# Modulated RMSNorm, SSD and LRU mixer, then product-key expert layer

A Trainium2 kernel in Tile, and a series of changes to it. Each change is traced through the code, then its result is given.

SyncE streams weight pieces into four `raw` slots. ScalarE and VectorE split each piece into a high and a low float32r half in four `hl` slots, and TensorE multiplies three of the half products into PSUM banks allotted by `bank(n)`. The first phase projects 73 tiles through the SSD and LRU branches while VectorE accumulates the remaining modulation vectors; the second phase picks top-16 keys and runs the expert blocks as `U` and `V` slots listed in `prog`. Side work waits in `bg` and `bg2` as pairs of a TensorE part and an elementwise part: `bg_pay` or `bg_pop` traces the first part, and the next `mid()` traces the second. The framework derives semaphore waits from tile accesses, and a tile's slot is free again once all of its accessors have finished.

## The inputs

The reference program's inputs, by name, type and shape:

~~~text
x: float32 [1, 256, 2048]
c: float32 [1, 2048]
w_ada: float32 [1, 2048, 12288]
b_ada: float32 [1, 12288]
norm1_g: float32 [1, 2048]
w_in: float32 [1, 2048, 9248]
lru_conv_w: float32 [1, 4, 2048]
lru_conv_b: float32 [1, 2048]
lru_w_a: float32 [1, 16, 128, 128]
lru_b_a: float32 [1, 16, 128]
lru_w_i: float32 [1, 16, 128, 128]
lru_b_i: float32 [1, 16, 128]
lru_lambda: float32 [1, 2048]
ssd_conv_w: float32 [1, 4, 3072]
ssd_conv_b: float32 [1, 3072]
ssd_dt_bias: float32 [1, 32]
ssd_a_log: float32 [1, 32]
ssd_d: float32 [1, 32]
ssd_norm_g: float32 [1, 2048]
w_out: float32 [1, 4096, 2048]
norm2_g: float32 [1, 2048]
peer_w_q: float32 [1, 2048, 2048]
peer_sub_keys: float32 [1, 8, 2, 128, 128]
peer_u: float32 [1, 16384, 2048]
peer_v: float32 [1, 16384, 2048]
final_norm_g: float32 [2048]
~~~

## The kernel

This version passes the check below. Parts that the changes do not touch are left out, as marked.

~~~python
import math
from contextlib import ExitStack
import concourse.bass as bass
import concourse.tile as tile
from concourse import mybir
from concourse._compat import with_exitstack
FT = mybir.dt.float32
FR = mybir.dt.float32r
F16 = mybir.dt.float16
F8 = mybir.dt.float8e4
U32 = mybir.dt.uint32
I32 = mybir.dt.int32
AF = mybir.ActivationFunctionType
OP = mybir.AluOpType
AX = mybir.AxisListType
T = 256
D = 2048
KD = D // 128
EPS = 1e-6
NE = 73
JB = 16
NB = 128 // JB
NRAW = 4
NHL = 4
ADA_IN = 1.25
ADA_OUT = 0.7
GSCALE = 4096.0
COLS = {}
# ... lines 29 to 34 left out
NCOL = _off
@with_exitstack
def hybrid_kernel(ctx, tc, xT, cols, w_ada, w_in, lru_w, w_out, w_q, keys, u_t, v_t, fng, out):
# ... lines 38 to 40 left out
    const = ctx.enter_context(tc.tile_pool(name="const", bufs=1))
    psum = ctx.enter_context(tc.tile_pool(name="psum", bufs=1, space=bass.MemoryType.PSUM))
    wp = ctx.enter_context(tc.tile_pool(name="wp", bufs=1))
    keep = ctx.enter_context(tc.tile_pool(name="keep", bufs=1))
    def bank(n):
        return psum.tile([128, 512], FT, name=f"b{n}")
    def bc(ap, *shape):
        return ap.to_broadcast(list(shape))
    cc = const.tile([128, NCOL], FT, name="cc")
    sp.dma_start(cc, cols)
    def col(name, i=0, n=1):
        o, w = COLS[name]
        return cc[:, o + i:o + i + n]
    ident = const.tile([128, 128], FT, name="ident")
    mask = const.tile([128, 128], FT, name="mask")
    ones = const.tile([128, 128], FT, name="ones")
    epsc = const.tile([128, 1], FT, name="epsc")
# ... lines 58 to 61 left out
    pool.affine_select(mask, ones, pattern=[[1, 128]], compare_op=OP.is_ge, fill=0.0,
                       base=0, channel_multiplier=-1)
    items = []
    half_in = [(e, h) for e in [72] + sum(([64 + g, 68 + g] + [48 + 4 * g + i for i in range(4)]
               + [32 + 4 * g + i for i in range(4)] for g in range(4)), [])
# ... lines 67 to 69 left out
    for e, h in half_in:
        items.append(w_in[e][:, h * 1024:(h + 1) * 1024])
    korder = list(range(16, 32)) + list(range(16))
    for h in range(2):
        for k in korder:
            items.append(w_out[k * 128:(k + 1) * 128, h * 1024:(h + 1) * 1024])
    q_order = [(0, 0), (1, 0), (0, 1), (1, 1)] + [(e, h) for e in range(2, 16) for h in range(2)]
    for e, h in q_order:
        items.append(w_q[e][:, h * 1024:(h + 1) * 1024])
    prog = [("U", j) for j in range(3 * JB)]
    prog += [("V", 0, h, j) for h in range(2) for j in range(JB)]
    for k in range(3, NB):
        for i in range(JB):
            prog.append(("U", k * JB + i))
            for r in range(2):
                h, j = divmod(2 * i + r, JB)
                prog.append(("V", k - 2, h, j))
    for b in (NB - 2, NB - 1):
        prog += [("V", b, h, j) for h in range(2) for j in range(JB)]
    for op in prog:
        if op[0] == "U":
            for h in range(2):
                items.append(u_t[op[1]][:, h * 1024:(h + 1) * 1024])
        else:
            items.append(v_t[op[1] * JB + op[3]][:, op[2] * 1024:(op[2] + 1) * 1024])
    st = {"dma": 0, "split": 0, "use": 0}
    raws, hls, los = {}, {}, []
    def issue_dma():
        n = st["dma"]
        if n < len(items):
            raws[n] = wp.tile([128, 1024], FT, name="raw", bufs=NRAW)
            sp.dma_start(raws[n], items[n])
            st["dma"] += 1
    def issue_split():
        n = st["split"]
        if n < len(items):
            r = raws.pop(n)
            t = wp.tile([128, 2, 1024], FR, name="hl", bufs=NHL)
            act.activation(t[:, 0], r, AF.Copy)
            hls[n] = t
            st["split"] += 1
            los.append((t, r))
        issue_lo(1 if n < len(items) else 0)
    def issue_lo(keep):
        while len(los) > keep:
            t, r = los.pop(0)
            dve.tensor_sub(t[:, 1], r, t[:, 0].bitcast(FT))
            issue_dma()
    def take():
        n = st["use"]
        st["use"] += 1
        return hls.pop(n)
    bg, bg2, later, credit = [], [], [], [0.0]
    def mid():
        fs = later[:]
        later.clear()
        for f in fs:
            f()
    def bg_pop():
        for q in (bg, bg2):
            if q:
                pf, ef, _ = q.pop(0)
                if pf:
                    pf()
                if ef:
                    later.append(ef)
    def bg_pay(c):
        credit[0] = min(credit[0] + c, 6.0)
        first = True
        while bg and bg[0][2] <= credit[0] and (first or not bg[0][0]):
            credit[0] -= bg[0][2]
            bg_pop()
            first = False
    def bg_flush():
        while bg or bg2 or later:
            bg_pop()
            mid()
    def softplus(o, x, t):
        ops = [lambda: dve.scalar_tensor_tensor(t[0], x, -1.0, x, op0=OP.mult, op1=OP.max),
# ... lines 149 to 154 left out
        for d in (11, 9, 7, 5, 3, 1):
            ops.append(lambda: dve.tensor_mul(t[2], t[2], t[1]))
            ops.append(lambda d=d: dve.tensor_scalar(t[2], t[2], 2.0 / d, None, op0=OP.add))
        ops.append(lambda: dve.tensor_mul(t[2], t[2], t[0]))
        ops.append(lambda: dve.scalar_tensor_tensor(o, x, 0.0, t[2], op0=OP.max, op1=OP.add))
        return ops
    cact = const.tile([128, 16], FT, name="cact")
    act.activation(cact, col("c", 0, 16), AF.Silu)
    lsp = const.tile([128, 16], FT, name="lsp")
    lspn = const.tile([128, 16], FT, name="lspn")
    tq = const.tile([128, 5, 16], FT, name="tq")
    nega = const.tile([128, 1], FT, name="nega")
    act.activation(nega, col("alog"), AF.Exp)
    dve.tensor_scalar(nega, nega, -1.0, None, op0=OP.mult)
    mod = const.tile([128, 6, 16], FT, name="mod")
    mixs = ExitStack()
    mix = mixs.enter_context(tc.tile_pool(name="mix", bufs=1))
    ar = {}
    n_a = 32
    def ada_load(n):
        q, r = divmod(n, 8)
        sec, c4 = divmod(r, 4)
        ar[n] = wp.tile([128, 4, 512], FT, name="hl", bufs=NHL)
        o = (1 - sec) * D + q * 512
        sp.dma_start(ar[n], w_ada[c4 * 512:(c4 + 1) * 512, o:o + 512].rearrange("(k p) d -> p k d", p=128))
    for n in range(NHL):
        ada_load(n)
    xx = mix.tile([128, 2, 16, 256], FT, name="xx", tag="Y1")
    for h in range(2):
        sp.dma_start(xx[:, 0, h * 8:(h + 1) * 8, :], xT[:, h * 8:(h + 1) * 8, :])
    for q in range(4):
        act.activation(xx[:, 1, 4 * q:4 * q + 4, :], xx[:, 0, 4 * q:4 * q + 4, :], AF.Square)
    p_ss = bank(6)
    for k in range(16):
        pe.matmul(p_ss[:, :256], ones, xx[:, 1, k, :], start=(k == 0), stop=(k == 15))
    rstd1 = mix.tile([128, 256], FT, name="rstd1", tag="rs")
    act.activation(rstd1, p_ss[:, :256], AF.Sqrt, scale=1.0 / D, bias=epsc)
    hT = keep.tile([128, 16, 2, 256], FR, name="H")
    for n in range(n_a):
        q, r = divmod(n, 8)
        sec, c4 = divmod(r, 4)
        w = ar.pop(n)
        if c4 == 0:
            aa = mix.tile([128, 2, 512], FT, name="aa", bufs=2, tag="aa")
        for i in range(4):
            a, cs = aa[:, i % 2], cact[:, 4 * c4 + i:4 * c4 + i + 1]
            if c4 == 0 and i < 2:
                dve.tensor_scalar(a, w[:, i], cs, None, op0=OP.mult)
            else:
                dve.scalar_tensor_tensor(a, w[:, i], cs, a, op0=OP.mult, op1=OP.add)
        if n + NHL < n_a:
            ada_load(n + NHL)
        else:
            issue_dma()
        if n == 4:
# ... lines 210 to 213 left out
        if c4 == 0:
            mid()
        if c4 == 3:
            p = bank(7)
            for i in range(4):
                for u in range(2):
                    pe.matmul(p[:, i:i + 1], aa[:, u, i * 128:(i + 1) * 128], ones[:, 0:1],
                              start=(u == 0), stop=(u == 1))
            def fin(p=p, q=q, sec=sec):
                q4 = slice(4 * q, 4 * q + 4)
                dve.tensor_add(mod[:, sec, q4], p[:, :4], col("b_ada", 16 * sec + 4 * q, 4))
# ... lines 225 to 232 left out
                for k in range(4 * q, 4 * q + 4):
                    dve.tensor_sub(hT[:, k, 1, :], xx[:, 0, k, :], hT[:, k, 0, :].bitcast(FT))
            later.append(fin)
    mid()
    for _ in range(NHL):
        issue_split()
    adq = [(s, h, k) for s in (2, 3, 4, 5) for h in range(2) for k in range(16)]
    ada = {"dma": 0, "use": 0, "acc": None, "bank": 6}
    adr = {}
    def ada_dma():
        n = ada["dma"]
        if n < len(adq):
            s, h, k = adq[n]
            adr[n] = mix.tile([128, 1024], FT, name="adr", bufs=3)
            o = {2: 2, 3: 4, 4: 3, 5: 5}[s] * D + h * 1024
            sp.dma_start(adr[n], w_ada[k * 128:(k + 1) * 128, o:o + 1024])
            ada["dma"] += 1
    pedue = []
    def pe_due(slot):
        while pedue and pedue[0][0] <= slot:
            pedue.pop(0)[1]()
    def ada_step(slot):
        u = ada["use"]
        if u >= len(adq):
            return
        if u == 0:
            for _ in range(3):
                ada_dma()
        s, h, k = adq[u]
        w = adr.pop(u)
        if k == 0:
            ada["acc"] = mix.tile([128, 1024], FT, name="adacc", bufs=2)
            dve.tensor_scalar(ada["acc"], w, cact[:, 0:1], None, op0=OP.mult)
        else:
            a = ada["acc"]
            dve.scalar_tensor_tensor(a, w, cact[:, k:k + 1], a, op0=OP.mult, op1=OP.add)
        ada["use"] += 1
        ada_dma()
        if k == 15:
            a = ada["acc"]
            def fin():
                p = bank(ada["bank"])
                for i in range(8):
                    pe.matmul(p[:, i:i + 1], a[:, i * 128:(i + 1) * 128], ones[:, 0:1], start=True, stop=True)
                later.append(lambda: dve.tensor_add(mod[:, s, 8 * h:8 * h + 8], p[:, :8],
                                                    col("b_ada", 16 * s + 8 * h, 8)))
            pedue.append((slot + 2, fin))
    adt = [0.0]
    def ada_tick(rate, slot):
        adt[0] += rate
        while adt[0] >= 1.0:
            adt[0] -= 1.0
            ada_step(slot)
    y_ssd = None
    y_lru = {}
    L = [f"L{i}" for i in range(8)]
    def conv(o, ps, wname, wi, bcol):
        w = [col(wname, wi * 4 + i) for i in range(4)]
        act.activation(o, ps, AF.Identity, scale=w[3], bias=bcol)
        for d in (1, 2, 3):
            dve.scalar_tensor_tensor(o[:, d:], ps[:, :T - d], w[3 - d], o[:, d:], op0=OP.mult, op1=OP.add)
    def split_to(hi, lo, src):
        act.activation(hi, src, AF.Copy)
        dve.tensor_sub(lo, src, hi.bitcast(FT))
    S = {}
    def dt_evac(ps):
        t1 = mix.tile([128, 4, 256], FT, name="dtt1", tag=L[0])
        t2 = mix.tile([128, 4, 256], FT, name="dtt2", tag=L[1])
        acs = mix.tile([128, 256], FT, name="acs")
# ... lines 302 to 304 left out
        def part(k):
            def go():
                for f in ops[7 * k:7 * k + 7]:
                    f()
            return go
# ... lines 310 to 318 left out
        def cols_pe():
            S["pc"] = bank(6)[:, :160].rearrange("p (a b) -> p a b", a=5)
            for i, src in enumerate((acs[:32, :128], acs[:32, 128:], o[:32, :128], o[:32, 128:],
                                     t2[:32, 2, :128])):
                pe.transpose(S["pc"][:, i, :], src, ident[:32, :32])
        def cols_ew():
            S["cols"] = mix.tile([128, 5, 32], FT, name="scols")
            act.activation(S["cols"], S["pc"], AF.Copy)
        bg.extend([(None, part(0), 0), (None, part(1), 0), (None, lambda: (part(2)(), scan()), 0),
                   (None, None, 0), (cols_pe, cols_ew, 0)])
    def lam_ops():
# ... lines 330 to 342 left out
    def ssd_steps(g):
        h0 = 8 * g
        xs, zs, B, C = S["xs"], S["zs"], S["B"], S["C"]
        M, CE, R, Y, Z = {}, {}, {}, {}, {}
        def a_pe():
            for c in range(2):
                Z["a", c] = b = bank(6 + c)
                for i in range(4):
                    pe.transpose(b[:, i * 128:(i + 1) * 128], xs[i][:, c * 128:(c + 1) * 128], ident)
        def a_ew():
            cl = S["cols"]
            Z["xdt"] = mix.tile([128, 2, 512], FT, name="xdt", tag=L[2])
            Z["xs"] = mix.tile([128, 2, 512], FT, name="xdest", tag=L[4])
            for o, c, k in ((Z["xs"][:, 0], 0, 4), (Z["xdt"][:, 0], 0, 2), (Z["xdt"][:, 1], 1, 3)):
                dve.tensor_tensor(o.rearrange("p (h q) -> p h q", h=8),
                                  Z["a", c].rearrange("p (h q) -> p h q", h=8),
                                  bc(cl[:, k, h0:h0 + 8][:, :, None], 128, 8, 64), op=OP.mult)
        def b_pe():
            Z["b6"], Z["b7"] = bank(6), bank(7)
            pe.transpose(Z["b6"][:, :128], B[:, :128], ident)
            for c in range(2):
                s = slice(c * 128, (c + 1) * 128)
                pe.matmul(Z["b7"][:, s], B[:, s], C[:, s], start=True, stop=True)
        def b_ew():
            Z["t"] = t = mix.tile([128, 3, 128], FT, name="cbt", tag=L[5])
            act.activation(t[:, 2], Z["b6"][:, :128], AF.Copy)
            dve.tensor_tensor(t[:, 0:2], Z["b7"][:, :256].rearrange("p (c l) -> p c l", c=2),
                              bc(mask[:, None, :], 128, 2, 128), op=OP.mult)
        def st_pe():
            Z["st"] = bank(6)
            pe.matmul(Z["st"], Z["t"][:, 2], Z["xs"][:, 0], start=True, stop=True)
        def st_ew():
            act.activation(Z["xs"][:, 1], Z["st"], AF.Copy)
        def r_pe(m):
            R[m] = bank(3 + m % 2)
            for hh in range(2):
                h = h0 + 2 * m + hh
                pe.matmul(R[m][:, hh * 256:(hh + 1) * 256], bc(ident[:, h:h + 1], 128, 128), S["acs"],
                          start=True, stop=True)
        def r_ew(m):
            cl = S["cols"]
            rv = R[m].rearrange("p (h c l) -> p h c l", h=2, c=2)
            if m % 2 == 0:
                Z["D"] = mix.tile([128, 2, 512], FT, name="Dm", tag="aa", bufs=2)
# ... lines 387 to 391 left out
            ee = mix.tile([128, 2, 128], FT, name="Ee", bufs=2, tag="ri")
# ... lines 393 to 395 left out
        def m_ew(m):
            dve.tensor_tensor(M[m], M[m], bc(Z["t"][:, None, 0:2], 128, 2, 2, 128), op=OP.mult)
            pool.tensor_tensor(CE[m], CE[m], bc(C[:, None, 128:], 128, 2, 128), op=OP.mult)
        def y_pe(m):
            Y[m] = b = bank(5 + 2 * (m % 2))
            for hh in range(2):
                q = slice(hh * 64, hh * 64 + 64)
# ... lines 403 to 406 left out
        def y_ew(m):
            if m == 0:
                Z["y"] = mix.tile([128, 4, 256], FT, name="yv", tag=L[0])
                Z["sq"] = mix.tile([128, 4, 256], FT, name="sqv", tag=L[1])
# ... lines 411 to 414 left out
        def h_pe():
            Z["h"] = bank(6)
            for m in range(4):
                pe.matmul(Z["h"][:, :256], ones, Z["sq"][:, m], start=(m == 0), stop=(m == 3))
        def h_ew():
            Z["rs"] = rs = mix.tile([128, 256], FT, name="rstd", tag="rs")
            act.activation(rs, Z["h"][:, :256], AF.Sqrt, scale=1.0 / 512, bias=epsc)
            dve.reciprocal(rs, rs)
# ... lines 423 to 432 left out
        def seq(*fs):
            def go():
                for f in fs:
                    if isinstance(f, tuple):
                        f[0](f[1])
                    else:
                        f()
            return go
        bg.extend([(a_pe, a_ew, 0),
                   (seq(b_pe, (r_pe, 0)), seq(b_ew, (r_ew, 0)), 0),
                   (seq(st_pe, (r_pe, 1)), seq((m_ew, 0), st_ew, (r_ew, 1)), 0),
# ... lines 444 to 448 left out
    LR = {"w": {}}
    def lru_gates(b, i):
        h = 4 * b + i
        xc = LR["xc"][:, i]
        Z = {}
        def g_pe():
            w = LR["w"].pop(h)
            Z["p"] = p = bank(3 + i % 2)
            for s in range(2):
                pe.matmul(p[:, s * 256:(s + 1) * 256], w[:, s], xc, start=True, stop=True)
            lru_w_load()
        def g_ew():
            if i == 0:
                LR.update(a=keep.tile([128, 4, 256], FT, name="X0"),
                          m=keep.tile([128, 4, 256], FT, name="X1"),
                          gx=keep.tile([128, 4, 256], FT, name="X2"))
            r, gx, p = LR["a"][:, i], LR["gx"][:, i], Z["p"]
            act.activation(r, p[:, :256], AF.Sigmoid, bias=col("lba", h))
            act.activation(gx, p[:, 256:], AF.Sigmoid, bias=col("lbi", h))
            act.activation(LR["m"][:, i], r, AF.Tanh, scale=lsp[:, h:h + 1])
            pool.tensor_tensor(gx, gx, xc, op=OP.mult)
        return g_pe, g_ew, 0
    def lru_scan(b):
        def s1():
            LR["h"] = hh = keep.tile([128, 4, 256], FT, name="X3")
# ... lines 474 to 480 left out
        def s2():
            for i in range(4):
                dve.tensor_tensor_scan(LR["h"][:, i], LR["a"][:, i], LR["gx"][:, i], 0.0,
                                       op0=OP.mult, op1=OP.add)
        return [(None, s1, 0), (None, s2, 0)]
    def lru_out(b):
        t = LR["gg"]
        def o1():
            act.activation(t, t, AF.Gelu_apprx_tanh)
            pool.tensor_tensor(t, t, LR["h"], op=OP.mult)
        def o2():
            for q in range(2):
                n = 2 * b + q
                y_lru[n] = mix.tile([128, 2, 2, 256], FR, name="ylru", tag=L[n])
                act.activation(y_lru[n][:, :, 0], t[:, 2 * q:2 * q + 2], AF.Copy)
            for q in range(2):
                y = y_lru[2 * b + q]
                dve.tensor_sub(y[:, :, 1], t[:, 2 * q:2 * q + 2], y[:, :, 0].bitcast(FT))
        return [(None, o1, 0), (None, o2, 0)]
    nw = 0
    def lru_w_load():
        nonlocal nw
        if nw < 16:
            t = mix.tile([128, 2, 128], FT, name="wai", bufs=2)
            sp.dma_start(t, lru_w[nw])
            LR["w"][nw] = t
            nw += 1
    def evac(e, ps):
        nonlocal y_ssd
        if e == 72:
            y_ssd = mix.tile([128, 16, 2, 256], FR, name="yssd", tag="Y1")
            dt_evac(ps)
            bg2.extend([(None, None, 0)] * 12 + lam_ops())
        elif e >= 48:
            if 64 <= e < 68:
                S["B"] = o = mix.tile([128, 256], FT, name="Bt", tag=L[6])
            elif e >= 68:
                S["C"] = o = mix.tile([128, 256], FT, name="Ct", tag=L[7])
            else:
                i = (e - 48) % 4
                if i == 0:
                    t = mix.tile([128, 4, 256], FT, name="xst", tag="xs")
                    S["xs"] = [t[:, k] for k in range(4)]
                o = S["xs"][i]
            conv(o, ps, "scw", e - 48, col("scb", e - 48))
            act.activation(o, o, AF.Silu)
            if 48 <= e < 64 and (e - 48) % 4 == 3:
                t = mix.tile([128, 4, 256], FT, name="zst", tag="zs")
                S["zs"] = [t[:, k] for k in range(4)]
                ssd_steps((e - 48) // 4)
        elif e >= 32:
            act.activation(S["zs"][(e - 32) % 4], ps, AF.Silu)
        elif e >= 16:
            b, i = divmod(e - 16, 4)
            if i == 0:
                LR["xc"] = mix.tile([128, 4, 256], FT, name="xct", tag="aa", bufs=2)
            conv(LR["xc"][:, i], ps, "lcw", e - 16, col("lcb", e - 16))
            bg2.append(lru_gates(b, i))
            if i == 3:
                bg2.extend(lru_scan(b))
        else:
            b, i = divmod(e, 4)
            if i == 0:
                LR["gg"] = mix.tile([128, 4, 256], FT, name="ggt", tag="zs")
            act.activation(LR["gg"][:, i], ps, AF.Copy)
            if i == 3:
                bg2.extend(lru_out(b))
    slot = 0
    for e in etiles:
        ps = bank(slot % 3)[:, :256]
        for h in range(2):
            w = take()
# ... lines 553 to 556 left out
                pe.matmul(ps, wh, hT[:, k, 0, :], start=(k == 0), stop=False)
                pe.matmul(ps, wh, hT[:, k, 1, :], start=False, stop=False)
                pe.matmul(ps, wl, hT[:, k, 0, :], start=False, stop=(k == 15))
            issue_split()
            if h == 0:
                mid()
                if slot > 0:
                    ada_tick(ADA_IN, slot)
        if e == 16:
            for _ in range(2):
                lru_w_load()
        bg_pop()
        ada["bank"] = (slot + 2) % 3
        pe_due(slot)
        later.append(lambda e=e, ps=ps: evac(e, ps))
        slot += 1
    x2 = {}
    def x_load(i):
        x2[i] = keep.tile([128, 4, 256], FT, name=f"X{i}")
        sp.dma_start(x2[i], xT[:, 4 * i:4 * i + 4, :])
    ssq = mix.tile([128, 256], FT, name="ssq", tag="acs")
    x2d = ctx.enter_context(tc.tile_pool(name="x2d", bufs=1, space=bass.MemoryType.DRAM)).tile(
        [T, D], FT, name="x2d")
    def x2_evac(k, o, sq):
        xk = x2[k // 4][:, k % 4]
        dve.scalar_tensor_tensor(xk, o, mod[:, 2, k:k + 1], xk, op0=OP.mult, op1=OP.add)
        act.activation(sq, xk, AF.Square)
    def x2_rows(tb, q, bk):
        b = bank(bk)
        for i in range(4):
            k = 4 * q + i
            pe.transpose(b[:, i * 128:(i + 1) * 128], x2[k // 4][:, k % 4, tb * 128:(tb + 1) * 128], ident)
        t = mix.tile([128, 512], FT, name="xrow", tag="aa", bufs=2)
        act.activation(t, b, AF.Copy)
        sp.dma_start(x2d[tb * 128:(tb + 1) * 128, q * 512:(q + 1) * 512], t)
    mid()
    for h in range(2):
        ada["bank"] = (7, 0)[h]
        ob = [bank(n) for n in ((0, 1, 2, 5) if h == 0 else (3, 4, 6, 7))]
        for n, k in enumerate(korder):
            w = take()
            y = y_ssd[:, k - 16] if k >= 16 else y_lru[k // 2][:, k % 2]
            for d in range(8):
                o = ob[d // 2][:, (d % 2) * 256:(d % 2) * 256 + 256]
                wh = w[:, 0, d * 128:(d + 1) * 128]
                wl = w[:, 1, d * 128:(d + 1) * 128]
                pe.matmul(o, wh, y[:, 0], start=(n == 0 and d % 2 == 0), stop=False, skip_group_check=True)
# ... lines 604 to 606 left out
            if n % 2 == 0:
                mid()
                bg_pop()
            if not (h and n > 28):
                ada_tick(ADA_OUT, slot)
            pe_due(slot)
            slot += 1
            if h == 0 and n == 15:
                bg_flush()
                for i in range(4):
                    x_load(i)
        if h == 0:
            def ev0(ob=ob):
                for d in range(8):
                    sq = mix.tile([128, 256], FT, name="sqo", tag="ri", bufs=2)
                    x2_evac(d, ob[d // 2][:, (d % 2) * 256:(d % 2) * 256 + 256], sq if d else ssq)
                    if d:
                        pool.tensor_tensor(ssq, ssq, sq, op=OP.add)
            later.append(ev0)
            mid()
    p_ss = bank(0)
    for d in range(8):
        sq = mix.tile([128, 256], FT, name="sqo", tag="ri", bufs=2)
# ... lines 630 to 633 left out
    rstd2 = mix.tile([128, 256], FT, name="rstd2", tag="rs")
# ... lines 635 to 639 left out
    h2 = keep.tile([128, 16, 2, 256], FR, name="H")
    for k in range(16):
        t = mix.tile([128, 256], FT, name="h2t", tag="ri", bufs=2)
        dve.scalar_tensor_tensor(t, x2[k // 4][:, k % 4], mod[:, 3, k:k + 1], rstd2, op0=OP.mult, op1=OP.mult)
        act.activation(h2[:, k, 0], t, AF.Identity, bias=mod[:, 4, k:k + 1])
        dve.scalar_tensor_tensor(h2[:, k, 1], t, mod[:, 4, k:k + 1], h2[:, k, 0].bitcast(FT),
                                 op0=OP.add, op1=OP.subtract)
    while ada["use"] < len(adq):
        ada_step(slot)
    pe_due(slot + 9)
    mid()
    mixs.close()
    pr = ctx.enter_context(tc.tile_pool(name="pr", bufs=1))
    def mm_h2(ps, w, h, kk):
        k = 8 * h + kk
        wh = w[:, 0, kk * 128:(kk + 1) * 128]
        wl = w[:, 1, kk * 128:(kk + 1) * 128]
        pe.matmul(ps, wh, h2[:, k, 0], start=(k == 0), stop=False)
        pe.matmul(ps, wh, h2[:, k, 1], start=False, stop=False)
        pe.matmul(ps, wl, h2[:, k, 0], start=False, stop=(k == 15))
    def tile_h2(ps, pay=0.0):
        for h in range(2):
            w = take()
            for kk in range(8):
                mm_h2(ps, w, h, kk)
            issue_split()
            mid()
            bg_pay(pay)
    qT = pr.tile([128, 16, 256], FT, name="qT", tag="W2")
    kT = pr.tile([128, 16, 128], FT, name="kT", tag="W1")
    sp.dma_start(kT, keys)
    tk = pr.tile([128, 8192], FT, name="tk", tag="A8")
    sub = [tk[:, i * 2048:(i + 1) * 2048].rearrange("p (a b) -> p a b", a=16) for i in range(2)]
    big = [tk[:, 4096 + i * 2048:4096 + (i + 1) * 2048] for i in range(2)]
    iota = const.tile([128, 16], FT, name="iota")
    iota16 = const.tile([128, 128], F16, name="iota16")
    pool.iota(iota, pattern=[[1, 16]], base=0, channel_multiplier=0, allow_small_or_imprecise_dtypes=True)
    pool.iota(iota16, pattern=[[1, 128]], base=0, channel_multiplier=0, allow_small_or_imprecise_dtypes=True)
    iT = pr.tile([128, 256], F16, name="iT")
    jT = pr.tile([128, 256], F16, name="jT")
    gT = pr.tile([128, 2, 256], F16, name="gT")
    g2 = [keep.tile([128, 1024], FT, name=f"X{i}") for i in range(2)]
    NEG = -3.0e38
    TK = []
    for tb in range(2):
        a = pr.tile([128, D], FT, name=f"ts{tb}", tag=f"acc{tb}")
        TK.append(dict(v16=a[:, 0:256].rearrange("p (e k) -> p e k", e=16),
                       xf=a[:, 256:512].rearrange("p (e k) -> p e k", e=16),
                       tv=a[:, 512:640].rearrange("p (h k) -> p h k", h=8),
# ... lines 689 to 694 left out
    def sub_steps(hq):
        P = {}
        def s_pe():
            for tb in range(2):
                P[tb] = b = bank(6 + tb)
                for i in range(4):
                    e = 4 * hq + i
                    pe.matmul(b[:, i * 128:(i + 1) * 128], qT[:, e, tb * 128:(tb + 1) * 128], kT[:, e, :],
                              start=True, stop=True)
        def s_ew():
            for tb in range(2):
                act.activation(sub[tb][:, 4 * hq:4 * hq + 4, :],
                               P[tb].rearrange("p (a b) -> p a b", a=4), AF.Copy)
        def top(vals, idx, src, n):
            for f in (lambda t: dve.max(vals(t)[:, n, 0:8], src(t)),
                      lambda t: dve.max_index(idx(t)[:, n, 0:8], vals(t)[:, n, 0:8], src(t)),
                      lambda t: dve.match_replace(src(t), vals(t)[:, n, 0:8], src(t), NEG),
                      lambda t: dve.max(vals(t)[:, n, 8:16], src(t)),
                      lambda t: dve.max_index(idx(t)[:, n, 8:16], vals(t)[:, n, 8:16], src(t))):
                for tb in range(2):
                    f(tb)
        def top1(e):
            return lambda: top(lambda t: TK[t]["v16"], lambda t: TK[t]["x16"], lambda t: sub[t][:, e, :], e)
        def mkcand():
            for tb in range(2):
                e4 = slice(4 * hq, 4 * hq + 4)
                pool.tensor_copy(TK[tb]["xf"][:, e4], TK[tb]["x16"][:, e4])
                vv = TK[tb]["v16"][:, e4].rearrange("p (h s) k -> p h s k", s=2)
                o = big[tb].rearrange("p (h a b) -> p h a b", h=8, a=16)[:, 2 * hq:2 * hq + 2]
                dve.tensor_tensor(o, bc(vv[:, :, 0, :, None], 128, 2, 16, 16),
                                  bc(vv[:, :, 1, None, :], 128, 2, 16, 16), op=OP.add)
        def top2(h):
            return lambda: top(lambda t: TK[t]["tv"], lambda t: TK[t]["tp"],
                               lambda t: big[t].rearrange("p (h a) -> p h a", h=8)[:, h, :], h)
        return ([(s_pe, s_ew, 0.0), (None, None, 2.6)] + [(None, top1(4 * hq + i), 2.1) for i in range(4)]
                + [(None, mkcand, 1.4)] + [(None, top2(2 * hq + i), 3.5) for i in range(2)])
    def fin_steps():
        P = {}
        def soft():
            for tb in range(2):
                k = TK[tb]
                dve.tensor_scalar(k["ti"][:, 0], k["tp"], 4, None, op0=OP.logical_shift_right)
                dve.tensor_scalar(k["ti"][:, 1], k["tp"], 15, None, op0=OP.bitwise_and)
                dve.tensor_copy(k["sm"], k["tv"][:, :, 0])
            for tb in range(2):
                k = TK[tb]
                dve.tensor_copy(k["kf"], k["ti"])
                dve.tensor_tensor(k["tv"], k["tv"], bc(k["sm"][:, :, None], 128, 8, 16), op=OP.subtract)
                act.activation(k["tv"], k["tv"], AF.Exp)
        def soft2():
            for tb in range(2):
                dve.tensor_reduce(TK[tb]["sm"], TK[tb]["tv"], axis=AX.X, op=OP.add)
            for tb in range(2):
                dve.reciprocal(TK[tb]["sm"], TK[tb]["sm"])
            for tb in range(2):
                k = TK[tb]
                dve.tensor_tensor(k["tv"], k["tv"], bc(k["sm"][:, :, None], 128, 8, 16), op=OP.mult)
            for tb in range(2):
                dve.tensor_scalar(TK[tb]["tv"], TK[tb]["tv"], GSCALE, None, op0=OP.mult)
        def oh_v(s):
            return sub[s].rearrange("p a b -> p (a b)").rearrange("p (h r k) -> p h r k", h=8, r=16)
        def dec_a(tb, s):
            def go():
                k = TK[tb]
                dve.tensor_tensor(oh_v(s), bc(k["kf"][:, s, :, :, None], 128, 8, 16, 16),
                                  bc(iota[:, None, None, :], 128, 8, 16, 16), op=OP.is_equal)
                src = k["xf"].rearrange("p (h s) k -> p h s k", s=2)[:, :, s, None, :]
                pool.tensor_tensor(oh_v(s), oh_v(s), bc(src, 128, 8, 16, 16), op=OP.mult)
            return go
        def dec_b(tb, s):
            return lambda: dve.tensor_reduce(TK[tb]["ij"][:, s], oh_v(s), axis=AX.X, op=OP.add)
        def t_pe():
            for tb in range(2):
                P[tb] = p = bank(6 + tb)
                k = TK[tb]
                for i, src in enumerate((k["ij"][:, 0], k["ij"][:, 1], k["tv"])):
                    pe.transpose(p[:, i * 128:(i + 1) * 128], src.rearrange("p h k -> p (h k)"), ident)
        def t_ew():
            for tb in range(2):
                p = P[tb]
                s = slice(tb * 128, (tb + 1) * 128)
                act.activation(iT[:, s], p[:, 0:128], AF.Copy)
                act.activation(jT[:, s], p[:, 128:256], AF.Copy)
                act.activation(gT[:, 0, s], p[:, 256:384], AF.Copy)
                dve.tensor_sub(gT[:, 1, s], p[:, 256:384], gT[:, 0, s])
        return [(None, soft, 2.0), (None, soft2, 1.5), (None, dec_a(0, 0), 2.4), (None, dec_a(0, 1), 2.4),
                (None, dec_b(0, 0), 2.4), (None, dec_a(1, 0), 2.4), (None, dec_b(0, 1), 2.4),
                (None, dec_a(1, 1), 2.4), (None, dec_b(1, 0), 2.4), (None, dec_b(1, 1), 2.4),
                (None, None, 5.0), (None, None, 5.0), (t_pe, t_ew, 2.0)]
    def q_evac(e, p):
        act.activation(qT[:, e, :], p[:, :256], AF.Copy)
        if e % 4 == 3:
            bg.extend(sub_steps(e // 4))
        if e == 15:
            bg.extend(fin_steps())
            bg.extend(a_step(n) for n in range(16))
    def g2_steps(q):
        P = {}
        def g_pe():
            P[0] = b = bank(q)
            for i in range(4):
                k = 4 * q + i
                pe.matmul(b[:, i * 128:(i + 1) * 128], bc(mod[:, 5, k:k + 1], 128, 128), ident,
                          start=True, stop=True)
        def g_ew():
            act.activation(g2[q // 2][:, (q % 2) * 512:(q % 2 + 1) * 512], P[0], AF.Copy)
        return g_pe, g_ew, 0.0
    bg.extend(g2_steps(q) for q in range(4))
    pq = [bank(2), bank(3)]
    for h in range(2):
        w = [take(), take()]
        for kk in range(8):
            for e in range(2):
                mm_h2(pq[e][:, :256], w[e], h, kk)
        issue_split()
        issue_split()
    for e in range(2):
        later.append(lambda e=e: q_evac(e, pq[e]))
    for e in range(2, 16):
        p = bank(4 + e % 2)
        tile_h2(p[:, :256], 1.3)
        later.append(lambda e=e, p=p: q_evac(e, p))
    Wt, Wl, ob = {}, {}, {}
    NG = 16
    oh = {}
    def u_slot(j):
        b, jj = divmod(j, JB)
        if jj == 0:
            Wt[b] = pr.tile([128, JB, 256], FT, name="Wt", tag=f"W{b % 3}")
        p = bank(4 + j % 2)
        tile_h2(p[:, :256], 1.3)
        later.append(lambda: act.activation(Wt[b][:, jj, :], p[:, :256], AF.Gelu_apprx_tanh))
    def a_step(n):
        def go():
            if n == 0:
                oh["a"] = pr.tile([128, T, 128], F8, name="a8", tag="A8")
            s = slice(n * 16, (n + 1) * 16)
            dve.tensor_tensor(oh["a"][:, s], bc(iota16[:, None, :], 128, 16, 128),
                              bc(iT[:, s, None], 128, 16, 128), op=OP.is_equal, saturate=False)
        return None, go, 2.2
    def g_steps(b):
        pend = {}
        def onehot(n):
            s = slice(n * NG, (n + 1) * NG)
            o = pr.tile([128, NG, 2, JB], F16, name="ohb", bufs=4)
            dve.tensor_tensor(o[:, :, 1, :], bc(iota16[:, None, b * JB:(b + 1) * JB], 128, NG, JB),
                              bc(jT[:, s, None], 128, NG, JB), op=OP.is_equal)
            pool.tensor_tensor(o[:, :, 0, :], o[:, :, 1, :], bc(gT[:, 0, s, None], 128, NG, JB), op=OP.mult)
            pool.tensor_tensor(o[:, :, 1, :], o[:, :, 1, :], bc(gT[:, 1, s, None], 128, NG, JB), op=OP.mult)
            pend[n] = o
        def step(n):
            P = {}
            def g_pe():
                o = pend.pop(n)
                P[0] = pv = bank(6 + n % 2).rearrange("p (t s j) -> p t s j", t=NG, s=2)
                for t in range(NG):
                    pe.matmul(pv[:, t], oh["a"][:, n * NG + t], o[:, t], start=True, stop=True)
            def g_ew():
                if n + 3 < T // NG:
                    onehot(n + 3)
                gl = pr.tile([128, NG, JB], FT, name="gl", bufs=2)
                act.activation(gl, P[0][:, :, 1], AF.Copy)
                dve.tensor_tensor(gl, P[0][:, :, 0], gl, op=OP.add)
                w = Wt[b][:, :, n * NG:(n + 1) * NG].rearrange("p j t -> p t j")
                dve.scalar_tensor_tensor(w, gl, 1.0 / GSCALE, w, op0=OP.mult, op1=OP.mult)
            return g_pe, g_ew, 1.0
        def first():
            for n in range(3):
                onehot(n)
        return [(None, first, 0.8), (None, None, 0.0)] + [step(n) for n in range(T // NG)]
    vq = [(op[1], op[2], op[3] // 2) for op in prog if op[0] == "V" and op[3] % 2 == 0]
    vst = {"q": 0}
    def wsplit():
        n = vst["q"]
        if n < len(vq):
            b, h, q = vq[n]
            t = keep.tile([128, 2, 2, 256], FR, name=f"X{2 + n % 2}")
            split_to(t[:, 0], t[:, 1], Wt[b][:, 2 * q:2 * q + 2, :])
            Wl[b, h, q] = t
            vst["q"] += 1
    def v_slot(b, h, jj, pay=1.3):
        q, r = divmod(jj, 2)
        if jj == 0:
            for n in range(4):
                ob[n] = bank(n)
            if b == 0 and h == 0:
                wsplit()
# ... lines 882 to 885 left out
        for tb in range(2):
# ... lines 887 to 892 left out
            for c in range(2):
                vs = slice(c * 512, (c + 1) * 512)
                pe.matmul(ob[tb * 2 + c], w[:, 1, r, s], v[:, 0, vs], start=False, stop=(jj == JB - 1))
        issue_split()
        mid()
        bg_pay(pay)
        if jj == JB - 1:
            for tb in range(2):
                for c in range(2):
                    o = ob.pop(tb * 2 + c)
                    s = slice(h * 1024 + c * 512, h * 1024 + (c + 1) * 512)
                    a = acc[tb][:, s]
                    if b == 0:
                        act.activation(a, o, AF.Copy)
                    elif b < NB - 1:
                        dve.tensor_tensor(a, o, a, op=OP.add)
                    else:
                        t = fin[:, 3, (2 * h + c) * 512 % D:(2 * h + c) * 512 % D + 512]
                        dve.tensor_tensor(t, o, g2[h][:, c * 512:(c + 1) * 512], op=OP.mult)
                        dve.tensor_tensor(a, a, t, op=OP.add)
    def merge_step(tb, q):
        def go():
            s = slice(q * 512, (q + 1) * 512)
            a = acc[tb][:, s]
            dve.tensor_tensor(a, a, g2[q // 2][:, (q % 2) * 512:(q % 2 + 1) * 512], op=OP.mult)
            dve.tensor_tensor(a, a, fin[:, tb, s], op=OP.add)
        return None, go, 1.2
    acc = None
    for n, op in enumerate(prog):
        if op[0] == "U":
            u_slot(op[1])
            if op[1] == 2 * JB:
                bg.extend(g_steps(0))
            if op[1] == 3 * JB - 1:
                bg_flush()
                acc = [pr.tile([128, D], FT, name="acc", tag=f"acc{t}") for t in range(2)]
                bg.extend(g_steps(1) + g_steps(2))
            if op[1] >= 4 * JB and op[1] % JB == 0:
                mid()
                bg.extend(g_steps(op[1] // JB - 1))
        else:
            if op[2:] == (0, 0):
                if op[1] == NB - 2:
                    mid()
                    bg.extend(g_steps(NB - 1))
                if op[1] == NB - 1:
                    bg_flush()
                    fin = pr.tile([128, 4, D], FT, name="fin", tag="A8")
                    for tb in range(2):
                        sp.dma_start(fin[:, tb], x2d[tb * 128:(tb + 1) * 128, :])
                    sp.dma_start(fin[:, 2], bass.AP(tensor=fng.tensor, offset=fng.offset, ap=[[0, 128], [1, D]]))
                    bg.extend(merge_step(tb, q) for tb in range(2) for q in range(4))
            v_slot(*op[1:])
    rf = const.tile([128, 2], FT, name="rf")
    for tb in range(2):
        act.activation(fin[:, 3], acc[tb], AF.Square, accum_out=rf[:, tb:tb + 1])
        act.activation(rf[:, tb:tb + 1], rf[:, tb:tb + 1], AF.Sqrt, scale=1.0 / D, bias=epsc)
        dve.reciprocal(rf[:, tb:tb + 1], rf[:, tb:tb + 1])
        dve.scalar_tensor_tensor(acc[tb], acc[tb], rf[:, tb:tb + 1], fin[:, 2], op0=OP.mult, op1=OP.mult)
        sp.dma_start(out[tb * 128:(tb + 1) * 128, :], acc[tb])
def _layout(inp):
    import numpy as np
    def a(n):
        return np.asarray(inp[n])
    def colmaj(v):
        v = np.asarray(v)
        return v.reshape(-1, 128).T
    def pad128(v):
        o = np.zeros((128, 1), np.float32)
        o[:v.shape[0], 0] = v
        return o
    C = np.ascontiguousarray
# ... lines 965 to 991 left out
    f["fng"] = a("final_norm_g")
    return {k: C(v) for k, v in f.items()}
def kernel(**inputs):
    import concourse.bacc as _bacc
# ... lines 996 to 998 left out
    nc = _bacc.Bacc("TRN2", target_bir_lowering=False, num_devices=1)
    arrays = {f"in_{k}": v for k, v in _layout(inputs).items()}
    args = {k[3:]: nc.dram_tensor(k, v.shape, _mybir.dt.from_np(v.dtype), kind="ExternalInput").ap()
            for k, v in arrays.items()}
    o = nc.dram_tensor("out_0", (T, D), FT, kind="ExternalOutput").ap()
    with _tile.TileContext(nc) as tc:
# ... lines 1005 to 1010 left out
~~~

## The check

Each version is built for the chip and then run in the instruction-level simulator with its race detector on. The run must end, and the outputs must be finite and agree with the reference within bounds. A version can fail by a data race (a PSUM bank conflict among them), a semaphore race, a deadlock, NaN or inf, wrong values, a read of memory that it has not written, or a refusal by the build. The simulator fills memory that was never written with NaN and refuses most reads of bytes that still belong to an earlier tile. Tile gives a tile its slot at its first write; tiles of one tag take their slots in the order in which the code first writes them, while other ready work may be reordered; a deadlock over slots is found when the kernel is built.

## Change 1, to the kernel above

~~~diff
--- before.py
+++ after.py
@@ -836,7 +836,7 @@
         pend = {}
         def onehot(n):
             s = slice(n * NG, (n + 1) * NG)
-            o = pr.tile([128, NG, 2, JB], F16, name="ohb", bufs=4)
+            o = pr.tile([128, NG, 2, JB], F16, name="ohb", bufs=2)
             dve.tensor_tensor(o[:, :, 1, :], bc(iota16[:, None, b * JB:(b + 1) * JB], 128, NG, JB),
                               bc(jT[:, s, None], 128, NG, JB), op=OP.is_equal)
             pool.tensor_tensor(o[:, :, 0, :], o[:, :, 1, :], bc(gT[:, 0, s, None], 128, NG, JB), op=OP.mult)
@@ -850,8 +850,8 @@
                 for t in range(NG):
                     pe.matmul(pv[:, t], oh["a"][:, n * NG + t], o[:, t], start=True, stop=True)
             def g_ew():
-                if n + 3 < T // NG:
-                    onehot(n + 3)
+                if n + 2 < T // NG:
+                    onehot(n + 2)
                 gl = pr.tile([128, NG, JB], FT, name="gl", bufs=2)
                 act.activation(gl, P[0][:, :, 1], AF.Copy)
                 dve.tensor_tensor(gl, P[0][:, :, 0], gl, op=OP.add)
~~~

The change cuts the ohb slots from four to two and makes g_ew build the one-hot tile two steps ahead instead of three, while first still builds three. Two things are to be checked: whether the third onehot of first can obtain an ohb slot without a circular wait, and whether step(2) pops from pend a fully written tile for its own tokens.

`first` runs inside a `mid()` and asks for tiles 0, 1 and 2. Tiles 0 and 1 fill both slots, so the `is_equal` of tile 2 holds the Vector queue until tile 0 is free. Tile 0 is read by the 16 matmuls of `step(0)`. The `bg_pay(pay)` after that `mid()` adds 1.3 credits and `step(0)` costs 1.0, so its `g_pe` is traced with no TensorE work in between; `bg_flush` pops only the empty entry ahead of it. Those matmuls need tile 0, `oh["a"]` and bank 6, all served by work traced ahead of the waiting instruction. They run, tile 0 is freed, and no circle forms.

`g_ew` of `step(0)` calls `onehot(2)` again and replaces `pend[2]`. The surplus tile has only its own three writes as accessors, so it gives its slot back after them. The replacement covers the same tokens 32 to 47 and gets one Vector and two GpSimd writes. `step(2)` is popped after that `mid()`, so its matmuls wait for these writes. Later, tile n + 2 takes the slot of tile n, whose matmuls are already traced.

Verdict: it passes the check.

Result: the version passed the check.

## Change 2, to the kernel above

~~~diff
--- before.py
+++ after.py
@@ -106,14 +106,9 @@
             r = raws.pop(n)
             t = wp.tile([128, 2, 1024], FR, name="hl", bufs=NHL)
             act.activation(t[:, 0], r, AF.Copy)
+            dve.tensor_sub(t[:, 1], r, t[:, 0].bitcast(FT))
             hls[n] = t
             st["split"] += 1
-            los.append((t, r))
-        issue_lo(1 if n < len(items) else 0)
-    def issue_lo(keep):
-        while len(los) > keep:
-            t, r = los.pop(0)
-            dve.tensor_sub(t[:, 1], r, t[:, 0].bitcast(FT))
             issue_dma()
     def take():
         n = st["use"]
~~~

The change writes the low half of each hl tile inside issue_split, directly after the high half, and removes issue_lo and its one-item delay. Two things are to be checked: whether each raw tile is read by both split instructions before issue_dma refills its slot, and whether both halves of an hl tile are written before the matmuls that take() feeds.

The last four passes of the `n_a` loop call `issue_dma()` and fill the four `raw` slots. `issue_split` then pops `raws[n]`, traces `act.activation(t[:, 0], r, AF.Copy)`, traces `dve.tensor_sub(t[:, 1], r, t[:, 0].bitcast(FT))`, and only then calls `issue_dma()`, still under `if n < len(items)`. Each split therefore uses one raw tile and, while items remain, requests one, item n + 4. That load takes the slot of item n once both readers have finished, and both are traced ahead of it. No refill can land under a reader, and the wait points backward.

`hls[n] = t` stands after both writes, and `take()` obtains tiles only from `hls`. Every matmul on `w[:, 0, ...]` or `w[:, 1, ...]` is thus traced behind the write of its half, and the framework makes it wait for that write. The subtraction likewise waits for the ScalarE copy whose result it reads. When the items run out, `issue_split` traces nothing, and no low half is outstanding, so no final drain is needed.

Verdict: it passes the check.

Result: the version passed the check.

## Change 3, on top of change 1

~~~diff
--- before.py
+++ after.py
@@ -93,7 +93,7 @@
         else:
             items.append(v_t[op[1] * JB + op[3]][:, op[2] * 1024:(op[2] + 1) * 1024])
     st = {"dma": 0, "split": 0, "use": 0}
-    raws, hls, los = {}, {}, []
+    raws, hls = {}, {}
     def issue_dma():
         n = st["dma"]
         if n < len(items):
@@ -106,14 +106,9 @@
             r = raws.pop(n)
             t = wp.tile([128, 2, 1024], FR, name="hl", bufs=NHL)
             act.activation(t[:, 0], r, AF.Copy)
+            dve.tensor_sub(t[:, 1], r, t[:, 0].bitcast(FT))
             hls[n] = t
             st["split"] += 1
-            los.append((t, r))
-        issue_lo(1 if n < len(items) else 0)
-    def issue_lo(keep):
-        while len(los) > keep:
-            t, r = los.pop(0)
-            dve.tensor_sub(t[:, 1], r, t[:, 0].bitcast(FT))
             issue_dma()
     def take():
         n = st["use"]
@@ -261,7 +256,7 @@
         s, h, k = adq[u]
         w = adr.pop(u)
         if k == 0:
-            ada["acc"] = mix.tile([128, 1024], FT, name="adacc", bufs=2)
+            ada["acc"] = mix.tile([128, 1024], FT, name="adacc")
             dve.tensor_scalar(ada["acc"], w, cact[:, 0:1], None, op0=OP.mult)
         else:
             a = ada["acc"]
@@ -501,7 +496,7 @@
     def lru_w_load():
         nonlocal nw
         if nw < 16:
-            t = mix.tile([128, 2, 128], FT, name="wai", bufs=2)
+            t = mix.tile([128, 2, 128], FT, name="wai", bufs=3)
             sp.dma_start(t, lru_w[nw])
             LR["w"][nw] = t
             nw += 1
@@ -589,9 +584,8 @@
         t = mix.tile([128, 512], FT, name="xrow", tag="aa", bufs=2)
         act.activation(t, b, AF.Copy)
         sp.dma_start(x2d[tb * 128:(tb + 1) * 128, q * 512:(q + 1) * 512], t)
-    mid()
     for h in range(2):
-        ada["bank"] = (7, 0)[h]
+        ada["bank"] = (6, 0)[h]
         ob = [bank(n) for n in ((0, 1, 2, 5) if h == 0 else (3, 4, 6, 7))]
         for n, k in enumerate(korder):
             w = take()
@@ -787,7 +781,6 @@
             bg.extend(sub_steps(e // 4))
         if e == 15:
             bg.extend(fin_steps())
-            bg.extend(a_step(n) for n in range(16))
     def g2_steps(q):
         P = {}
         def g_pe():
@@ -800,7 +793,7 @@
             act.activation(g2[q // 2][:, (q % 2) * 512:(q % 2 + 1) * 512], P[0], AF.Copy)
         return g_pe, g_ew, 0.0
     bg.extend(g2_steps(q) for q in range(4))
-    pq = [bank(2), bank(3)]
+    pq = [bank(4), bank(5)]
     for h in range(2):
         w = [take(), take()]
         for kk in range(8):
@@ -859,8 +852,8 @@
                 dve.scalar_tensor_tensor(w, gl, 1.0 / GSCALE, w, op0=OP.mult, op1=OP.mult)
             return g_pe, g_ew, 1.0
         def first():
-            for n in range(3):
-                onehot(n)
+            onehot(0)
+            onehot(1)
         return [(None, first, 0.8), (None, None, 0.0)] + [step(n) for n in range(T // NG)]
     vq = [(op[1], op[2], op[3] // 2) for op in prog if op[0] == "V" and op[3] % 2 == 0]
     vst = {"q": 0}
@@ -907,7 +900,7 @@
                     elif b < NB - 1:
                         dve.tensor_tensor(a, o, a, op=OP.add)
                     else:
-                        t = fin[:, 3, (2 * h + c) * 512 % D:(2 * h + c) * 512 % D + 512]
+                        t = pr.tile([128, 512], FT, name="vt", tag="ohb", bufs=2)
                         dve.tensor_tensor(t, o, g2[h][:, c * 512:(c + 1) * 512], op=OP.mult)
                         dve.tensor_tensor(a, a, t, op=OP.add)
     def merge_step(tb, q):
@@ -917,6 +910,7 @@
             dve.tensor_tensor(a, a, g2[q // 2][:, (q % 2) * 512:(q % 2 + 1) * 512], op=OP.mult)
             dve.tensor_tensor(a, a, fin[:, tb, s], op=OP.add)
         return None, go, 1.2
+    bg.extend(a_step(n) for n in range(16))
     acc = None
     for n, op in enumerate(prog):
         if op[0] == "U":
~~~

The change writes low halves inside issue_split, resizes adacc and wai, drops a mid(), alters PSUM banks, queues a_step before the prog loop, trims first, and puts vt in ohb slots. Two things are to be checked: whether t_ew writes iT before any a_step reads it, and whether the last evac reads its bank before the output projection overwrites it.

`q_evac(15)` is still in `later` when `bg.extend(a_step(n) for n in range(16))` runs, so those entries stand ahead of `fin_steps()` and its `t_ew`. The last projection tile, slot 72, sits in bank 0, and without `mid()` its `evac` is traced behind the first output matmuls into that bank. The first order is a fault and the second a hazard, but the build stops far earlier.

`ada_tick` adds 1.25 per slot from slot 1. Step u = 15 falls in slot 13 and queues `fin` for slot 15; u = 16 falls in slot 14 and opens a second accumulator. `adacc` has one slot, held until `fin`'s matmuls read it, so `dve.tensor_scalar` waits, and the next `adr` load waits for its operand's slot.

In slot 15 `fin` needs bank (15 + 2) % 3 = 2, held by slot 14's `ps` (e = 53). Its reader, `conv`'s `dve.scalar_tensor_tensor`, is traced in slot 15's `mid()`. The Trainium skill (PSUM — Partial Sum Buffer) states that VectorE's queue is strict FIFO. So `tensor_scalar` waits for `fin`, `fin` for bank 2, bank 2 for `conv`, and `conv` for `tensor_scalar`.

Verdict: it deadlocks.

Result: the version deadlocked.

~~~text
DeadlockException: Deadlock detected!
Tile adr_1616 (needed by I-1617, InstDMACopy from kernel.py::243) is waiting for a slot of tag 'adr' (without tag= or offset=, a tile's tag is its name) of pool 'mix' (bufs=3); all of that tag's slots are held by adr_1446, adr_1449, adr_1529.
Tile adacc_1614 (needed by I-1615, InstTensorScalarPtr from kernel.py::260) is waiting for a slot of tag 'adacc' (without tag= or offset=, a tile's tag is its name) of pool 'mix' (bufs=1); all of that tag's slots are held by adacc_581.
Tile b2_1729 (needed by I-1730, InstMatmult from kernel.py::271) is waiting for a slot of tag 'b2' (without tag= or offset=, a tile's tag is its name) of pool 'psum' (bufs=1); all of that tag's slots are held by b2_1567.
[cut]
~~~

## Change 4, on top of change 1

~~~diff
--- before.py
+++ after.py
@@ -93,7 +93,7 @@
         else:
             items.append(v_t[op[1] * JB + op[3]][:, op[2] * 1024:(op[2] + 1) * 1024])
     st = {"dma": 0, "split": 0, "use": 0}
-    raws, hls, los = {}, {}, []
+    raws, hls = {}, {}
     def issue_dma():
         n = st["dma"]
         if n < len(items):
@@ -106,14 +106,9 @@
             r = raws.pop(n)
             t = wp.tile([128, 2, 1024], FR, name="hl", bufs=NHL)
             act.activation(t[:, 0], r, AF.Copy)
+            dve.tensor_sub(t[:, 1], r, t[:, 0].bitcast(FT))
             hls[n] = t
             st["split"] += 1
-            los.append((t, r))
-        issue_lo(1 if n < len(items) else 0)
-    def issue_lo(keep):
-        while len(los) > keep:
-            t, r = los.pop(0)
-            dve.tensor_sub(t[:, 1], r, t[:, 0].bitcast(FT))
             issue_dma()
     def take():
         n = st["use"]
@@ -859,8 +854,8 @@
                 dve.scalar_tensor_tensor(w, gl, 1.0 / GSCALE, w, op0=OP.mult, op1=OP.mult)
             return g_pe, g_ew, 1.0
         def first():
-            for n in range(3):
-                onehot(n)
+            onehot(0)
+            onehot(1)
         return [(None, first, 0.8), (None, None, 0.0)] + [step(n) for n in range(T // NG)]
     vq = [(op[1], op[2], op[3] // 2) for op in prog if op[0] == "V" and op[3] % 2 == 0]
     vst = {"q": 0}
@@ -907,7 +902,7 @@
                     elif b < NB - 1:
                         dve.tensor_tensor(a, o, a, op=OP.add)
                     else:
-                        t = fin[:, 3, (2 * h + c) * 512 % D:(2 * h + c) * 512 % D + 512]
+                        t = pr.tile([128, 512], FT, name="vt", tag="ohb", bufs=2)
                         dve.tensor_tensor(t, o, g2[h][:, c * 512:(c + 1) * 512], op=OP.mult)
                         dve.tensor_tensor(a, a, t, op=OP.add)
     def merge_step(tb, q):
~~~

The change writes each low half inside issue_split, has first build two one-hot tiles, and moves the last block's product from fin[:, 3] to a vt tile under the ohb tag. Two things are to be checked: whether vt receives ohb slots only after the last one-hot reads, and whether each raw tile is fully read before issue_dma refills its slot.

`vt` is written only where `b` is 7 and `jj` is 15. At the op `("V", 7, 0, 0)` the code calls `bg_flush()`, after which `bg` is empty and all sixteen steps of `g_steps(7)` have been traced. The matmuls of `step(14)` and `step(15)`, the last one-hot readers, are therefore traced before any `vt`. Both call sites give `bufs=2`, and the slots take the larger size, 2048 bytes per partition against 1024. Eight `vt` tiles follow. Each is written by one Vector instruction and read by the next, so the third finds the first already read. With `first` building tiles 0 and 1, `onehot(n + 2)` takes the slot of tile n, whose matmuls `g_pe` has already traced.

`issue_split` traces the ScalarE copy of `r`, then the Vector subtraction that reads `r`, then `issue_dma()`. One raw tile is used and one requested per call, so four stay outstanding. The load of item n + 4 waits for item n's two readers, both ahead of it. `hls[n] = t` follows both writes, so `take()` returns only tiles whose halves are both traced.

Verdict: it passes the check.

Result: the version passed the check.

## Change 5, on top of change 4

~~~diff
--- before.py
+++ after.py
@@ -256,7 +256,7 @@
         s, h, k = adq[u]
         w = adr.pop(u)
         if k == 0:
-            ada["acc"] = mix.tile([128, 1024], FT, name="adacc", bufs=2)
+            ada["acc"] = mix.tile([128, 1024], FT, name="adacc")
             dve.tensor_scalar(ada["acc"], w, cact[:, 0:1], None, op0=OP.mult)
         else:
             a = ada["acc"]
@@ -496,7 +496,7 @@
     def lru_w_load():
         nonlocal nw
         if nw < 16:
-            t = mix.tile([128, 2, 128], FT, name="wai", bufs=2)
+            t = mix.tile([128, 2, 128], FT, name="wai", bufs=3)
             sp.dma_start(t, lru_w[nw])
             LR["w"][nw] = t
             nw += 1
@@ -558,10 +558,9 @@
                 if slot > 0:
                     ada_tick(ADA_IN, slot)
         if e == 16:
-            for _ in range(2):
+            for _ in range(3):
                 lru_w_load()
         bg_pop()
-        ada["bank"] = (slot + 2) % 3
         pe_due(slot)
         later.append(lambda e=e, ps=ps: evac(e, ps))
         slot += 1
@@ -584,9 +583,8 @@
         t = mix.tile([128, 512], FT, name="xrow", tag="aa", bufs=2)
         act.activation(t, b, AF.Copy)
         sp.dma_start(x2d[tb * 128:(tb + 1) * 128, q * 512:(q + 1) * 512], t)
-    mid()
     for h in range(2):
-        ada["bank"] = (7, 0)[h]
+        ada["bank"] = (6, 0)[h]
         ob = [bank(n) for n in ((0, 1, 2, 5) if h == 0 else (3, 4, 6, 7))]
         for n, k in enumerate(korder):
             w = take()
@@ -782,7 +780,6 @@
             bg.extend(sub_steps(e // 4))
         if e == 15:
             bg.extend(fin_steps())
-            bg.extend(a_step(n) for n in range(16))
     def g2_steps(q):
         P = {}
         def g_pe():
@@ -795,7 +792,7 @@
             act.activation(g2[q // 2][:, (q % 2) * 512:(q % 2 + 1) * 512], P[0], AF.Copy)
         return g_pe, g_ew, 0.0
     bg.extend(g2_steps(q) for q in range(4))
-    pq = [bank(2), bank(3)]
+    pq = [bank(4), bank(5)]
     for h in range(2):
         w = [take(), take()]
         for kk in range(8):
@@ -912,6 +909,7 @@
             dve.tensor_tensor(a, a, g2[q // 2][:, (q % 2) * 512:(q % 2 + 1) * 512], op=OP.mult)
             dve.tensor_tensor(a, a, fin[:, tb, s], op=OP.add)
         return None, go, 1.2
+    bg.extend(a_step(n) for n in range(16))
     acc = None
     for n, op in enumerate(prog):
         if op[0] == "U":
~~~

The change resizes adacc and wai, preloads three LRU weights, drops the bank rotation and a mid(), moves the ada_step and pq banks, and queues a_step before the prog loop. Two things are to be checked: whether bank 6 tiles of ssd_steps are read before ada_step's fin overwrites them, and whether a_step runs only after fin_steps fills iT.

In the projection loop `ada["bank"]` now stays 6, a bank that `a_pe` and `b_pe` of `ssd_steps` use. At 1.25 steps per slot, u = 31 falls in slot 26 and queues `fin` for slot 28; u = 32 falls in slot 27 and opens a new accumulator. `adacc` has one slot, held until `fin`'s matmuls read it, so `dve.tensor_scalar` waits on the Vector queue.

Slot 27's `mid()` has queued `ssd_steps(2)`, and that slot's `bg_pop()` traces `a_pe` into bank 6. Its reader, `a_ew`'s `dve.tensor_tensor`, is traced in slot 28, behind `tensor_scalar`. Slot 28's `bg_pop()` traces `b_pe`, whose transpose needs bank 6; `pe_due(28)` traces `fin` after it. The Trainium skill (PSUM — Partial Sum Buffer) gives VectorE a strict FIFO and has matmuls start in program order. So `tensor_scalar` waits for `fin`, `fin` for `b_pe`, `b_pe` for `a_ew`, and `a_ew` for `tensor_scalar`. ScalarE's next `hl` split then starves behind stuck matmuls.

The `a_step` entries also precede `fin_steps()`, which `q_evac(15)` queues only later. That second fault lies after the projection loop and is never reached.

Verdict: it deadlocks.

Result: the version deadlocked.

~~~text
DeadlockException: Deadlock detected!
Tile adacc_2660 (needed by I-2661, InstTensorScalarPtr from kernel.py::260) is waiting for a slot of tag 'adacc' (without tag= or offset=, a tile's tag is its name) of pool 'mix' (bufs=1); all of that tag's slots are held by adacc_1614.
Tile adr_2662 (needed by I-2663, InstDMACopy from kernel.py::243) is waiting for a slot of tag 'adr' (without tag= or offset=, a tile's tag is its name) of pool 'mix' (bufs=3); all of that tag's slots are held by adr_2443, adr_2518, adr_2593.
Tile b6_2774 (needed by I-2776, InstMatmult from kernel.py::357) is waiting for a slot of tag 'b6' (without tag= or offset=, a tile's tag is its name) of pool 'psum' (bufs=1); all of that tag's slots are held by b6_2693.
[cut]
~~~

## Change 6, on top of change 4

~~~diff
--- before.py
+++ after.py
@@ -902,7 +902,7 @@
                     elif b < NB - 1:
                         dve.tensor_tensor(a, o, a, op=OP.add)
                     else:
-                        t = pr.tile([128, 512], FT, name="vt", tag="ohb", bufs=2)
+                        t = fin[:, 3, (2 * h + c) * 512 % D:(2 * h + c) * 512 % D + 512]
                         dve.tensor_tensor(t, o, g2[h][:, c * 512:(c + 1) * 512], op=OP.mult)
                         dve.tensor_tensor(a, a, t, op=OP.add)
     def merge_step(tb, q):
~~~

The change puts the last block's product back into a slice of fin[:, 3] instead of a vt tile under the ohb tag. Two things are to be checked: whether each slice of fin[:, 3] is added into acc before the other tb overwrites it, and whether the writes to fin[:, 3] stay clear of the fin rows that merge_step and the final scaling read.

The slice start `(2 * h + c) * 512 % D` is 0, 512, 1024 or 1536, so the four pairs of `h` and `c` use four separate pieces of row 3, and only the two values of `tb` share a piece. For each `tb` and `c` the loop traces `dve.tensor_tensor(t, o, ...)` and then `dve.tensor_tensor(a, a, t, op=OP.add)`. The write for `tb` = 1 comes after the add for `tb` = 0, on the same in-order engine, and the framework tracks it as a write after a read. Each product is consumed before it is replaced.

`fin` has four rows of 2048. The three DMAs fill rows 0, 1 and 2; `merge_step` reads `fin[:, tb, s]` with `tb` 0 or 1, and the final scaling reads `fin[:, 2]`. Row 3 is touched only by these products, their adds and afterwards by `act.activation(fin[:, 3], acc[tb], AF.Square, ...)`, which is traced behind all the adds and overwrites what they read, so the framework makes it wait for them. `fin` takes `A8` after `bg_flush()`, when the last matmuls on `oh["a"]` have been traced. The `ohb` tag keeps one call site with two slots.

Verdict: it passes the check.

Result: the version passed the check.
